# A change to a kernel

A Trainium2 kernel in raw Bass. Each change is traced through the code before it is run; then its result is given, and at the end why.

## The inputs

From the reference program:

~~~python
D_MODEL = 1024
BATCH = 1
SEQ = 1024
DEPTH = 1
CHUNK = 64
HEAD_DIM = 64
D_MIX = D_MODEL
ROPE_THETA = 10000.0
NORM_EPS = 1e-6
SUBLN_EPS = 1e-5
NEG_INF = -1e30
SWA_WIDTH = D_MIX // 2
SWA_HEADS = SWA_WIDTH // HEAD_DIM
SWA_KV_HEADS = 2
SWA_GROUP = SWA_HEADS // SWA_KV_HEADS
SWA_WINDOW = 128
SWA_WINDOW_CHUNKS = SWA_WINDOW // CHUNK
DIFF_WIDTH = D_MIX - SWA_WIDTH
DIFF_HEADS = DIFF_WIDTH // (2 * HEAD_DIM)
Q_BLOCK = 128
Q_A = SWA_HEADS * HEAD_DIM
K_A = SWA_KV_HEADS * HEAD_DIM
V_A = SWA_KV_HEADS * HEAD_DIM
G_A = SWA_WIDTH
Q_B = DIFF_HEADS * 2 * HEAD_DIM
K_B = DIFF_HEADS * 2 * HEAD_DIM
V_B = DIFF_HEADS * 2 * HEAD_DIM
G_B = DIFF_WIDTH
IN_COLS = [Q_A, K_A, V_A, G_A, Q_B, K_B, V_B, G_B]
SPLITS = [int(v) for v in np.cumsum(IN_COLS)[:-1]]
D_IN = int(sum(IN_COLS))
kernel_name = "hymba_swa_sink_diffattn_gated_trunk"
_drawn_inputs = setup_inputs
def setup_inputs(seed: int = 0) -> dict:
    key = jax.random.key(seed)
    ks = jax.random.split(key, 12)
    f32 = jnp.float32
    x = jax.random.normal(ks[0], (BATCH, SEQ, D_MODEL), f32)
    norm_w = 1.0 + 0.02 * jax.random.normal(ks[1], (DEPTH, D_MODEL), f32)
    w_in = jax.random.normal(ks[2], (DEPTH, D_MODEL, D_IN), f32) * D_MODEL ** -0.5
    sinks = 0.5 * jax.random.normal(ks[3], (DEPTH, SWA_HEADS), f32)
    lambda_q1 = 0.1 * jax.random.normal(ks[4], (DEPTH, HEAD_DIM), f32)
    lambda_k1 = 0.1 * jax.random.normal(ks[5], (DEPTH, HEAD_DIM), f32)
    lambda_q2 = 0.1 * jax.random.normal(ks[6], (DEPTH, HEAD_DIM), f32)
    lambda_k2 = 0.1 * jax.random.normal(ks[7], (DEPTH, HEAD_DIM), f32)
    subln_w = 1.0 + 0.02 * jax.random.normal(ks[8], (DEPTH, 2 * HEAD_DIM), f32)
    w_o = jax.random.normal(ks[9], (DEPTH, D_MIX, D_MODEL), f32) * D_MIX ** -0.5
    final_norm_w = 1.0 + 0.02 * jax.random.normal(ks[10], (D_MODEL,), f32)
    return {"x": x, "norm_w": norm_w, "w_in": w_in, "sinks": sinks,
            "lambda_q1": lambda_q1, "lambda_k1": lambda_k1,
            "lambda_q2": lambda_q2, "lambda_k2": lambda_k2,
            "subln_w": subln_w, "w_o": w_o, "final_norm_w": final_norm_w}
def setup_inputs(seed=0):
    import zlib
    import numpy as np
    out = dict(_drawn_inputs(seed))
    spreads = {}
    factors = {'norm_w': 3.843,
     'sinks': 64.0,
     'lambda_k1': 5.688,
     'lambda_q2': 6.038,
     'subln_w': 25.096,
     'final_norm_w': 8.493}
    for name, (base, spread) in spreads.items():
        noise = np.random.default_rng([zlib.crc32(name.encode()), seed]).standard_normal(out[name].shape)
        drawn = base * np.exp(spread * noise) if base else spread * noise
        out[name] = __import__('jax').numpy.asarray(drawn.astype(out[name].dtype))
    for name, factor in factors.items():
        out[name] = (out[name] * factor).astype(out[name].dtype)
    return out
~~~

## The kernel

This version passes the check below.

~~~python
from contextlib import ExitStack
import numpy as np
import concourse.bass as bass
from concourse import mybir
F32 = mybir.dt.float32
F32R = mybir.dt.float32r
ALU = mybir.AluOpType
ACT = mybir.ActivationFunctionType
AX_X = mybir.AxisListType.X
P = 128
S = 1024
D = 1024
HD = 64
KD = D // P
NS = S // P
HALF = 512
NEG = -1e30
CHUNK = 64
NB = 4
SCALE = HD ** -0.5
LAMBDA_INIT = 0.8 - 0.6
NORM_EPS = 1e-6
SUBLN_EPS = 1e-5
QA, KA, VA, GA, QB, KB, VB, GB = 0, 512, 640, 768, 1280, 1792, 2304, 2816
def weight_tiles():
    tiles = [("kb", 0), ("qb", 0), ("vb", 0)]
    for h, beside in zip(range(1, NB), (("va", 0), ("gb", 0), ("gb", 1))):
        tiles += [("kb", h), ("vb", h), ("qb", h), beside]
    tiles += [("qa", t) for t in range(4)] + [("ka", 0), ("gb", 2), ("gb", 3)] + [("ga", t) for t in range(4)]
    return tiles
TILES = weight_tiles()
NT = len(TILES)
STACKED = ("qb", "kb")
PROLOGUE = 4
WA = NB * NS
COLUMNS = {"qa": QA, "ka": KA, "va": VA, "ga": GA, "qb": QB, "kb": KB, "vb": VB, "gb": GB}
def make_plan():
    plan, waiting = [], []
    def project(half, a=0, b=3 * KD):
        plan.append(("proj", half, a, b))
    def after(half):
        plan.append(("copy", half))
        if half[1] == 1 and half[0] + 2 < NT:
            plan.append(("split", half[0] + 2))
        settle()
        waiting.append(half)
    def settle():
        for half in waiting:
            plan.append(("place", half))
            if TILES[half[0]][0] in STACKED:
                plan.append(("stack", half))
        waiting.clear()
    plan += [("xsquare", s) for s in range(3)] + [("xnorm", 0), ("split", 0)]
    for s in range(NS):
        plan += [("xsquare", s + 3)] if s + 3 < NS else []
        plan += [("xnorm", s + 1)] if s + 1 < NS else []
        plan += [("xturn", s)]
        plan += [("split", 1)] if s == 2 else []
        if s >= 3:
            half, a = [((0, 0), 0), ((0, 0), 12), ((1, 0), 0), ((1, 0), 12), ((0, 1), 0)][s - 3]
            project(half, a, 12 + a if s < NS - 1 else 24)
            if s != 3 and s != 5:
                after(half)
    plan += [("lambda",)]
    for half in ((1, 1), (2, 0), (2, 1)):
        project(half)
        after(half)
        if half == (2, 0):
            plan += [("scores", 0, 0), ("scores", 0, 1)]
    plan += [("softmax", 0)]
    fills = []
    for h in range(1, NB):
        n = 3 + 4 * (h - 1)
        fills += [[x] for x in ((n, 0), (n, 1), (n + 1, 0), (n + 1, 1), (n + 2, 0), (n + 3, 0), (n + 2, 1), (n + 3, 1))]
    n = 3 + 4 * (NB - 1)
    fills += [[(n + t, 0), (n + t, 1)] for t in range(4)]
    fills += [[(t, h)] for t in range(n + 4, NT) for h in range(2)]
    steps = WA + 2 * NS
    fills += [[] for _ in range(steps - len(fills))]
    windowed_gates = 0
    for w in range(steps):
        fill = fills[w]
        if fill:
            project(fill[0], 0, 12 if len(fill) == 1 else 24)
        if w + 1 < steps:
            plan += [("scores", w + 1, m) for m in range(2) if w + 1 < WA or m == (w + 1) % 2]
        if len(fill) == 2:
            after(fill[0])
        plan += [("turns", w)]
        if fill:
            project(fill[-1], 12 if len(fill) == 1 else 0, 24)
        if w + 1 < steps:
            plan += [("softmax", w + 1)]
        if fill:
            after(fill[-1])
        else:
            settle()
        plan += [("values", w)]
        if not fill and w >= WA:
            done = sum(st[0] == "split" for st in plan)
            plan += [("split", n) for n in range(done, min(done + 2, NT + KD))]
            ready = (w - WA + 1) // 2
            plan += [("gate", i) for i in range(windowed_gates, min(windowed_gates + 2, ready))]
            windowed_gates = min(windowed_gates + 2, ready)
    settle()
    plan += [("gate", i) for i in range(windowed_gates, NS)]
    done = sum(st[0] == "split" for st in plan)
    plan += [("split", n) for n in range(done, NT + KD)]
    plan += [("msplit", 0), ("msplit", 1)]
    for i in range(NS):
        plan += [("out", i), ("result", i)]
        plan += [("msplit", i + 2)] if i + 2 < NS else []
    return plan
PLAN = make_plan()
def build(nc, x, norm_w, w_in, sinks, lq1, lk1, lq2, lk2, subln_w, w_o, final_w, cos_t, sin_t, out):
    x_rows = x.rearrange("b (i p) d -> p (b i) d", p=P)
    out_rows = out.rearrange("b (i p) d -> p (b i) d", p=P)
    w_cols = w_in.rearrange("l (k p) c -> p (l k) c", p=P)
    with ExitStack() as ctx:
        def keep(name, shape, dt=F32):
            return ctx.enter_context(nc.sbuf_tensor(name, shape, dt))
        ident = keep("ident", [P, P])
        w_raw = keep("w_raw", [P, 2, KD, P])
        w_hi = keep("w_hi", [P, 2, KD, P], F32R)
        w_lo = keep("w_lo", [P, 2, KD, P], F32R)
        o_b = keep("o_b", [P, NB, NS, P])
        raw = keep("raw", [P, 2, HALF])
        swp = keep("swp", [P, 2, HALF])
        o_sq = keep("o_sq", [P, 4, P])
        minus_half = keep("minus_half", [P, 8])
        ss = keep("ss", [P, 6, 8])
        ms = keep("ms", [P, 6, 8])
        rstd = keep("rstd", [P, 6, 8])
        lam_in = keep("lam_in", [P, 4, HD])
        lam_s = keep("lam_s", [P, 8])
        lam_junk = keep("lam_junk", [P, 2, HD])
        neg_lam = keep("neg_lam", [P, 1])
        sub_w = keep("sub_w", [P, 1])
        sub_ws = keep("sub_ws", [P, 1])
        sink = keep("sink", [P, 8])
        neg_sink = keep("neg_sink", [P, 8])
        nmax = keep("nmax", [P, 2, 4])
        rsum = keep("rsum", [P, 2, 4])
        rinv = keep("rinv", [P, 2, 4])
        esink = keep("esink", [P, 2, 4])
        with ExitStack() as early:
            def first(name, shape, dt=F32):
                return early.enter_context(nc.sbuf_tensor(name, shape, dt))
            kb = first("kb", [P, 2, 2, S], F32R)
            qb = first("qb", [P, 2, 2, S], F32R)
            vb = first("vb", [P, 2, NS, P])
            qa = first("qa", [P, 4, S])
            va = first("va", [P, NS, P])
            pr = first("pr", [P, 2, S])
            at = first("at", [P, 2, S])
            aT = first("aT", [P, 2, HALF])
            cos = first("cos", [P, S])
            sin = first("sin", [P, S])
            xT_hi = first("xT_hi", [P, KD, S], F32R)
            xT_lo = first("xT_lo", [P, KD, S], F32R)
        with ExitStack() as tail:
            def last_of(name, shape, dt=F32):
                return tail.enter_context(nc.sbuf_tensor(name, shape, dt))
            ka = last_of("ka", [P, 2, S])
            mixA = last_of("mixA", [P, 4, S])
            gA = last_of("gA", [P, 4, S])
            mix_hi = last_of("mix_hi", [P, 2, KD, P], F32R)
            mix_lo = last_of("mix_lo", [P, 2, KD, P], F32R)
            x_again = last_of("x_again", [P, 2, D])
            y = last_of("y", [P, 2, D])
            res = last_of("res", [P, 2, D])
            fin_w = last_of("fin_w", [P, D])
            unused = last_of("unused", [P, D])
            wo_hi = last_of("wo_hi", [P, KD, D], F32R)
            wo_lo = last_of("wo_lo", [P, KD, D], F32R)
        x_in = o_b[:].rearrange("p h i e -> p (h i e)").rearrange("p (b d) -> p b d", d=D)
        mixB = o_b[:].rearrange("p h i e -> p h (i e)")
        norm_row = at[:, 1, :]
        at_a = at[:].rearrange("p b (h k) -> p b h k", h=4)
        pr_a = pr[:].rearrange("p b (h k) -> p b h k", h=4)
        def psum(name, shape):
            return ctx.enter_context(nc.psum_tensor(name, shape, F32))
        pS = psum("pS", [P, 2, 1024])
        pT = psum("pT", [P, 2, HALF])
        pO = psum("pO", [P, HALF])
        pP = psum("pP", [P, HALF])
        pS_a = pS[:].rearrange("p b (h k) -> p b h k", h=4)
        def sem(name):
            return ctx.enter_context(nc.semaphore(name))
        const_in = sem("const_in")
        norm_in = sem("norm_in")
        table_in = sem("table_in")
        x_in_s = [sem(f"x_in{b}") for b in range(4)]
        const_ok = sem("const_ok")
        lam_dot = sem("lam_dot")
        lam_exp = sem("lam_exp")
        x_ss = sem("x_ss")
        x_rstd = sem("x_rstd")
        x_norm = sem("x_norm")
        turn_ok = sem("turn_ok")
        turn_act = sem("turn_act")
        turn_dve = sem("turn_dve")
        xhi_ok = sem("xhi_ok")
        w_in_s = [sem(f"w_in{b}") for b in range(2)]
        w_hi_ok = sem("w_hi_ok")
        w_lo_ok = sem("w_lo_ok")
        proj_ok = sem("proj_ok")
        copy_ok = sem("copy_ok")
        gate_ok = sem("gate_ok")
        swap_s = [sem(f"swap{b}") for b in range(2)]
        rope_mul = sem("rope_mul")
        rope_ok = sem("rope_ok")
        stack_hi = sem("stack_hi")
        stack_lo = sem("stack_lo")
        stack_s = [sem(f"stack{b}") for b in range(2)]
        ka_zero = sem("ka_zero")
        scores_ok = [sem(f"scores_ok{m}") for m in range(2)]
        max_ok = [sem(f"max_ok{m}") for m in range(2)]
        exp_ok = [sem(f"exp_ok{m}") for m in range(2)]
        esink_ok = sem("esink_ok")
        at_ok = sem("at_ok")
        av_ok = sem("av_ok")
        o_copied = sem("o_copied")
        o_ss = sem("o_ss")
        o_rstd = sem("o_rstd")
        o_norm = sem("o_norm")
        mixa_ok = sem("mixa_ok")
        mhi_ok = sem("mhi_ok")
        mlo_ok = sem("mlo_ok")
        out_ok = sem("out_ok")
        y_ok = sem("y_ok")
        y_ss = sem("y_ss")
        y_rstd = sem("y_rstd")
        res_ok = sem("res_ok")
        x_again_s = [sem(f"x_again{b}") for b in range(2)]
        fin_in = sem("fin_in")
        stored = [sem(f"stored{b}") for b in range(2)]
        dve_chain = sem("dve_chain")
        pool_chain = sem("pool_chain")
        projs = [st[1] for st in PLAN if st[0] == "copy"]
        kind_of = [TILES[t][0] for t, _ in projs]
        number = {ph: n for n, ph in enumerate(projs)}
        n_attention = max(n for n, ph in enumerate(projs) if PLAN.index(("copy", ph)) < PLAN.index(("values", WA + 2 * NS - 1)))
        def count(n, kinds):
            return sum(k in kinds for k in kind_of[:n])
        ROTARY, VALUE, GATE = ("qa", "ka", "qb", "kb"), ("va", "vb"), ("ga", "gb")
        def bank_no(n):
            return n % 4 if n < PROLOGUE or n > n_attention else 4
        def bank(n):
            b = bank_no(n)
            return pP[:, :] if b == 4 else pS[:, b // 2, (b % 2) * HALF:(b % 2 + 1) * HALF]
        turns = []
        for st in PLAN:
            if st[0] == "xturn":
                turns += [("x", st[1], r) for r in range(2)]
            if st[0] == "place" and TILES[st[1][0]][0] in VALUE:
                turns.append(("v", st[1]))
            if st[0] == "place" and TILES[st[1][0]][0] == "gb":
                turns.append(("o", st[1]))
            if st[0] == "turns":
                w = st[1]
                n_turns = (w % NS + 4) // 4 if w < WA else (1 if w < WA + 2 else 2)
                turns += [("a", w, r) for r in range(n_turns)]
        turn_no = {t: n for n, t in enumerate(turns)}
        att_turns = [t for t in turns if t[0] == "a"]
        att_no = {t: n for n, t in enumerate(att_turns)}
        def turns_of(w):
            return [t for t in att_turns if t[1] == w]
        def turns_read(n, kinds):
            return sum(t[0] in kinds for t in turns[:n + 1])
        def wait_bank_free(pe, n):
            earlier = [j for j in range(n) if bank_no(j) == bank_no(n)]
            if earlier:
                pe.wait_ge(copy_ok, earlier[-1] + 1)
                if kind_of[earlier[-1]] in GATE:
                    pe.wait_ge(gate_ok, count(earlier[-1] + 1, GATE))
            if n > n_attention:
                pe.wait_ge(exp_ok[bank_no(n) // 2], WA + NS)
        def wait_stage_free(eng, n):
            if n < 2:
                return
            if kind_of[n - 2] == "gb":
                eng.wait_ge(turn_dve, turns_read(turn_no[("o", projs[n - 2])], ("x", "o")))
            elif kind_of[n - 2] == "ga":
                eng.wait_ge(gate_ok, count(n - 1, GATE))
            elif kind_of[n - 2] in VALUE:
                eng.wait_ge(turn_ok, turn_no[("v", projs[n - 2])] + 1)
            elif kind_of[n - 2] in STACKED:
                eng.wait_ge(stack_s[n % 2], stacked(n - 2))
            else:
                eng.wait_ge(rope_ok, count(n - 1, ROTARY))
        def swaps(n):
            return 64 * sum(kind_of[j] in ROTARY for j in range(n % 2, n + 1, 2))
        def stacked(n):
            return 16 * sum({"kb": 4, "qb": 8}.get(kind_of[j], 0) for j in range(n % 2, n + 1, 2))
        def tile_done(kind, j, half=1):
            return number[(TILES.index((kind, j)), half)] + 1
        def o_visit(w):
            return w // 4 if w < WA else NS + w - WA
        def visit(w):
            return w if w < WA else WA + (w - WA) // 2
        def o_stat(stat, v):
            return stat[:, 2 + v // 2, 4 * (v % 2):4 * (v % 2) + 4]
        def columns_a(i):
            return (P, P) if i == 0 else (CHUNK, P + CHUNK)
        block = ctx.enter_context(nc.Block())
        @block.sync
        def _(sp):
            def load_w(n):
                if n >= NT + KD:
                    return
                if n >= 2:
                    sp.wait_ge(w_hi_ok, n - 1)
                    sp.wait_ge(w_lo_ok, n - 1)
                b = n % 2
                if n >= NT:
                    e = n - NT
                    dst = w_raw[:, b].rearrange("p k c -> p (k c)")
                    for g in range(2):
                        r = g * 4 * HD + e * HD if e < 4 else e * P + g * HD
                        sp.dma_start(dst[g * HD:(g + 1) * HD], w_o[0, r:r + HD, :]).then_inc(w_in_s[b], 16)
                    return
                kind, j = TILES[n]
                for g in range(2):
                    if kind in ("qa", "ga"):
                        c = COLUMNS[kind] + g * 4 * HD + j * HD
                        sp.dma_start(w_raw[:, b, :, g * HD:(g + 1) * HD], w_cols[:, :, c:c + HD]).then_inc(w_in_s[b], 16)
                    else:
                        c = COLUMNS[kind] + j * P
                        k = slice(g * KD // 2, (g + 1) * KD // 2)
                        sp.dma_start(w_raw[:, b, k, :], w_cols[:, k, c:c + P]).then_inc(w_in_s[b], 16)
            sp.dma_start(x_in[:, 0, :], x_rows[:, 0, :]).then_inc(x_in_s[0], 16)
            sp.dma_start(norm_row, norm_w[0:1, :].broadcast_to([P, D])).then_inc(norm_in, 16)
            for b in range(1, 4):
                sp.dma_start(x_in[:, b, :], x_rows[:, b, :]).then_inc(x_in_s[b], 16)
            load_w(0)
            load_w(1)
            for dst, src in ((lam_in[:, 0], lq1[0:1, :].broadcast_to([P, HD])),
                             (lam_in[:, 1], lk1[0:1, :].broadcast_to([P, HD])),
                             (lam_in[:, 2], lq2[0:1, :].broadcast_to([P, HD])),
                             (lam_in[:, 3], lk2[0:1, :].broadcast_to([P, HD])),
                             (sub_w[:], subln_w.rearrange("l e -> e l")),
                             (sink[:], sinks[0:1, :].broadcast_to([P, 8]))):
                sp.dma_start(dst, src).then_inc(const_in, 16)
            sp.dma_start(cos[:], cos_t).then_inc(table_in, 16)
            sp.dma_start(sin[:], sin_t).then_inc(table_in, 16)
            for st in PLAN:
                if st[0] == "xturn" and st[1] + 4 < NS:
                    s = st[1] + 4
                    sp.wait_ge(turn_ok, 2 * st[1] + 2)
                    sp.dma_start(x_in[:, s % 4, :], x_rows[:, s, :]).then_inc(x_in_s[s % 4], 16)
                if st[0] == "split":
                    load_w(st[1] + 2)
                if st[0] == "copy" and TILES[st[1][0]][0] in ROTARY:
                    n = number[st[1]]
                    sp.wait_ge(copy_ok, n + 1)
                    for q in range(4):
                        to, fr = 32 * q, 32 * (q ^ 1)
                        sp.dma_start(swp[to:to + 32, n % 2, :], raw[fr:fr + 32, n % 2, :]).then_inc(swap_s[n % 2], 16)
                if st[0] == "stack":
                    (t, half), n = st[1], number[st[1]]
                    kind, j = TILES[t]
                    frames = slice(half * HALF, (half + 1) * HALF)
                    low, high = slice(0, HD), slice(HD, P)
                    hi, lo = swp[:, n % 2, :], raw[:, n % 2, :]
                    sp.wait_ge(stack_lo, count(n + 1, STACKED))
                    if kind == "kb":
                        if j >= 2:
                            for m in range(2):
                                sp.wait_ge(scores_ok[m], NS * (j - 1))
                        k = kb[:, j % 2].bitcast(F32)
                        copies = [(k[low, 0, frames], hi[low]), (k[high, 0, frames], lo[low]),
                                  (k[low, 1, frames], lo[high]), (k[high, 1, frames], hi[high])]
                    else:
                        if j >= 1:
                            for m in range(2):
                                sp.wait_ge(scores_ok[m], NS * (j - 1) + 4 * (half + 1))
                        q = qb[:].bitcast(F32)
                        copies = [(q[low, 0, 0, frames], hi[low]), (q[low, 1, 0, frames], lo[low]),
                                  (q[high, 0, 0, frames], lo[low]), (q[high, 1, 0, frames], hi[low]),
                                  (q[low, 0, 1, frames], lo[high]), (q[low, 1, 1, frames], hi[high]),
                                  (q[high, 0, 1, frames], hi[high]), (q[high, 1, 1, frames], lo[high])]
                    for dst, src in copies:
                        sp.dma_start(dst, src).then_inc(stack_s[n % 2], 16)
                if st == ("msplit", 0):
                    sp.wait_ge(rope_ok, count(len(projs), ROTARY))
                    sp.dma_start(fin_w[:], final_w.rearrange("(o d) -> o d", o=1).broadcast_to([P, D])).then_inc(fin_in, 16)
                    sp.wait_ge(av_ok, len(att_turns))
                    for b in range(2):
                        sp.dma_start(x_again[:, b, :], x_rows[:, b, :]).then_inc(x_again_s[b], 16)
                if st[0] == "result":
                    i = st[1]
                    sp.wait_ge(res_ok, i + 1)
                    sp.dma_start(out_rows[:, i, :], res[:, i % 2, :]).then_inc(stored[i % 2], 16)
                    if i + 2 < NS:
                        sp.dma_start(x_again[:, i % 2, :], x_rows[:, i + 2, :]).then_inc(x_again_s[i % 2], 16)
            for b in range(2):
                sp.wait_ge(stored[b], 16 * NS // 2)
        @block.tensor
        def _(pe):
            def turn(t, blocks):
                n = turn_no[t]
                if n >= 2 and turns[n - 2][0] in ("x", "o"):
                    pe.wait_ge(turn_dve, turns_read(n - 2, ("x", "o")))
                elif n >= 2:
                    pe.wait_ge(turn_act, turns_read(n - 2, ("a", "v")))
                for k, src in enumerate(blocks):
                    tr = pe.transpose(pT[:, n % 2, k * P:(k + 1) * P], src, ident[:])
                tr.then_inc(turn_ok, 1)
            pe.wait_ge(const_ok, 1)
            for st in PLAN:
                if st[0] == "xturn":
                    s = st[1]
                    pe.wait_ge(x_norm, s + 1)
                    for r in range(2):
                        turn(("x", s, r), [x_in[:, s % 4, (4 * r + k) * P:(4 * r + k + 1) * P] for k in range(4)])
                if st[0] == "proj":
                    (t, half), a, b = st[1:]
                    n = number[st[1]]
                    if a == 0:
                        if half == 0:
                            pe.wait_ge(w_hi_ok, t + 1)
                            pe.wait_ge(w_lo_ok, t + 1)
                        if t == 0:
                            pe.wait_ge(turn_dve, NS * (half + 1))
                        wait_bank_free(pe, n)
                    frames = slice(half * HALF, (half + 1) * HALF)
                    for q in range(a, b):
                        k, part = q // 3, q % 3
                        w = (w_hi, w_hi, w_lo)[part][:, t % 2, k, :]
                        xt = (xT_hi, xT_lo, xT_hi)[part][:, k, frames]
                        mm = pe.matmul(bank(n), w, xt, start=(q == 0), stop=(q == 3 * KD - 1))
                    if b == 3 * KD:
                        mm.then_inc(proj_ok, 1)
                if st[0] == "place" and TILES[st[1][0]][0] in VALUE:
                    n = number[st[1]]
                    pe.wait_ge(copy_ok, n + 1)
                    turn(("v", st[1]), [raw[:, n % 2, k * P:(k + 1) * P] for k in range(4)])
                if st[0] == "place" and TILES[st[1][0]][0] == "gb":
                    t, half = st[1]
                    h = TILES[t][1]
                    pe.wait_ge(o_norm, 2 * h + half + 1)
                    turn(("o", st[1]), [o_b[:, h, 4 * half + k, :] for k in range(4)])
                if st[0] == "scores" and st[1] < WA:
                    w, m = st[1:]
                    h, i = w // NS, w % NS
                    if i in (0, NS // 2) and m == 0:
                        for kind in ("kb", "qb"):
                            n = tile_done(kind, h, 2 * i // NS) - 1
                            pe.wait_ge(stack_s[n % 2], stacked(n))
                    if w == 0:
                        pe.wait_ge(copy_ok, PROLOGUE)
                    else:
                        pe.wait_ge(exp_ok[m], w)
                    keys = (i + 1) * P
                    for c in range(0, keys, HALF):
                        e = min(keys, c + HALF)
                        for v in range(2):
                            mm = pe.matmul(pS[:, m, c:e], qb[:, v, m, i * P:(i + 1) * P], kb[:, h % 2, m, c:e],
                                           start=(v == 0), stop=(v == 1))
                    mm.then_inc(scores_ok[m], 1)
                if st[0] == "scores" and st[1] >= WA:
                    w, m = st[1:]
                    i = (w - WA) // 2
                    if i == 0:
                        pe.wait_ge(rope_ok, count(tile_done("ka", 0), ROTARY))
                    pe.wait_ge(exp_ok[m], visit(w))
                    c, nk = columns_a(i)
                    for t in range(4):
                        mm = pe.matmul(pS_a[:, m, t, c:c + nk], qa[:, t, i * P:(i + 1) * P],
                                       ka[:, m, (i + 1) * P - nk:(i + 1) * P], start=True, stop=True)
                    mm.then_inc(scores_ok[m], 1)
                if st[0] == "turns":
                    w = st[1]
                    pe.wait_ge(at_ok, w + 1)
                    for t in turns_of(w):
                        if w < WA:
                            turn(t, [at[:, w % 2, k * P:(k + 1) * P]
                                     for k in range(4 * t[2], min(4 * t[2] + 4, w % NS + 1))])
                        else:
                            c = (t[2] if w >= WA + 2 else 1) * P
                            turn(t, [at_a[:, w % 2, hh, c:c + P] for hh in range(4)])
                if st[0] == "values":
                    w = st[1]
                    if o_visit(w) >= 1 and (w >= WA or w % 4 == 0):
                        pe.wait_ge(o_copied, o_visit(w))
                    for t in turns_of(w):
                        pe.wait_ge(turn_act, turns_read(turn_no[t], ("a", "v")))
                        src = aT[:, att_no[t] % 2, :]
                        if w < WA:
                            h, i = w // NS, w % NS
                            if i in (0, 4) and t[2] == 0:
                                v = ("v", (TILES.index(("vb", h)), i // 4))
                                pe.wait_ge(turn_act, turns_read(turn_no[v], ("a", "v")))
                            for k in range(4 * t[2], min(4 * t[2] + 4, i + 1)):
                                mm = pe.matmul(pO[:, (i % 4) * P:(i % 4 + 1) * P], src[:, (k % 4) * P:(k % 4 + 1) * P],
                                               vb[:, h % 2, k, :], start=(k == 0), stop=(k == i))
                        else:
                            i = (w - WA) // 2
                            if i == 0:
                                v = ("v", (TILES.index(("va", 0)), 1))
                                pe.wait_ge(turn_act, turns_read(turn_no[v], ("a", "v")))
                            k = i - len(turns_of(w)) + 1 + t[2]
                            mm = pe.matmul(pO[:, :], va[:, k, :], src, start=(t is turns_of(w)[0]),
                                           stop=(t is turns_of(w)[-1]))
                        mm.then_inc(av_ok, 1)
                if st[0] == "out":
                    i = st[1]
                    b = i % 2
                    if i == 0:
                        for m in range(2):
                            pe.wait_ge(exp_ok[m], WA + NS)
                        pe.wait_ge(w_hi_ok, NT + KD)
                        pe.wait_ge(w_lo_ok, NT + KD)
                    if i >= 2:
                        pe.wait_ge(y_ok, i - 1)
                    pe.wait_ge(mlo_ok, i + 1)
                    for c in range(2):
                        cols = slice(c * HALF, (c + 1) * HALF)
                        for q in range(3 * KD):
                            k, part = q // 3, q % 3
                            mm = pe.matmul(pS[:, b, cols], (mix_hi, mix_hi, mix_lo)[part][:, b, k, :],
                                           (wo_hi, wo_lo, wo_hi)[part][:, k, cols], start=(q == 0), stop=(q == 3 * KD - 1))
                    mm.then_inc(out_ok, 1)
        @block.scalar
        def _(act):
            def copy(out_, in_, scale=1.0):
                return nc.scalar.activation(out_, in_, ACT.Copy, scale=scale)
            for st in PLAN:
                if st[0] == "lambda":
                    act.wait_ge(lam_dot, 2)
                    nc.scalar.activation(lam_s[:, 2:4], lam_s[:, 0:2], ACT.Exp).then_inc(lam_exp, 1)
                if st[0] == "xsquare":
                    s = st[1]
                    act.wait_ge(x_in_s[s % 4], 16 * (s // 4 + 1))
                    if s:
                        act.wait_ge(x_ss, s)
                    nc.scalar.activation(pr[:, 0, :], x_in[:, s % 4, :], ACT.Square,
                                         accum_out=ss[:, 0, s:s + 1]).then_inc(x_ss, 1)
                if st[0] == "xturn":
                    s = st[1]
                    for r in range(2):
                        n = turn_no[("x", s, r)]
                        act.wait_ge(turn_ok, n + 1)
                        copy(xT_hi[:, 4 * r:4 * r + 4, s * P:(s + 1) * P],
                             pT[:, n % 2, :].rearrange("p (k s) -> p k s", k=4)).then_inc(xhi_ok, 1)
                if st[0] == "split":
                    n = st[1]
                    act.wait_ge(w_in_s[n % 2], 32 * (n // 2 + 1))
                    if n < NT:
                        if n >= 2:
                            act.wait_ge(proj_ok, number[(n - 2, 1)] + 1)
                        copy(w_hi[:, n % 2], w_raw[:, n % 2]).then_inc(w_hi_ok, 1)
                    else:
                        if n == NT:
                            act.wait_ge(proj_ok, len(projs))
                        copy(wo_hi[:, n - NT, :], w_raw[:, n % 2].rearrange("p k c -> p (k c)")).then_inc(w_hi_ok, 1)
                if st[0] == "copy":
                    n = number[st[1]]
                    act.wait_ge(proj_ok, n + 1)
                    wait_stage_free(act, n)
                    if kind_of[n] in GATE:
                        nc.scalar.activation(raw[:, n % 2, :], bank(n), ACT.Tanh, scale=0.5).then_inc(copy_ok, 1)
                    else:
                        copy(raw[:, n % 2, :], bank(n), SCALE if kind_of[n][0] == "q" else 1.0).then_inc(copy_ok, 1)
                if st[0] == "stack":
                    n = number[st[1]]
                    act.wait_ge(rope_ok, count(n + 1, ROTARY))
                    copy(swp[:, n % 2, :].bitcast(F32R), raw[:, n % 2, :]).then_inc(stack_hi, 1)
                if st[0] == "place" and TILES[st[1][0]][0] in VALUE:
                    n = turn_no[("v", st[1])]
                    (t, half), j = st[1], TILES[st[1][0]][1]
                    act.wait_ge(turn_ok, n + 1)
                    if TILES[t][0] == "vb":
                        if j >= 2:
                            act.wait_ge(av_ok, sum(x_[1] < NS * (j - 1) for x_ in att_turns))
                        dst = vb[:, j % 2, 4 * half:4 * half + 4, :]
                    else:
                        dst = va[:, 4 * half:4 * half + 4, :]
                    copy(dst, pT[:, n % 2, :].rearrange("p (k s) -> p k s", k=4)).then_inc(turn_act, 1)
                if st[0] == "softmax":
                    w = st[1]
                    if w < WA:
                        keys = (w % NS + 1) * P
                        if w >= 1:
                            act.wait_ge(at_ok, w)
                        for m in range(2):
                            act.wait_ge(max_ok[m], w + 1)
                            nc.scalar.activation(pr[:, m, 0:keys], pS[:, m, 0:keys], ACT.Exp, bias=nmax[:, m, 0:1],
                                                 accum_out=rsum[:, m, 0:1]).then_inc(exp_ok[m], 1)
                    else:
                        m, i = w % 2, (w - WA) // 2
                        c, nk = columns_a(i)
                        act.wait_ge(at_ok, w if w < WA + 1 else w - 1)
                        act.wait_ge(max_ok[m], visit(w) + 1)
                        for t in range(4):
                            e = nc.scalar.activation(pr_a[:, m, t, c:c + nk], pS_a[:, m, t, c:c + nk], ACT.Exp,
                                                     bias=nmax[:, m, t:t + 1], accum_out=rsum[:, m, t:t + 1])
                        e.then_inc(exp_ok[m], 1)
                        nc.scalar.activation(esink[:, 1, :], esink[:, 0, :], ACT.Exp).then_inc(esink_ok, 1)
                if st[0] == "turns":
                    for t in turns_of(st[1]):
                        n, a = turn_no[t], att_no[t]
                        act.wait_ge(turn_ok, n + 1)
                        if a >= 2:
                            act.wait_ge(av_ok, a - 1)
                        width = P * min(4, st[1] % NS + 1 - 4 * t[2]) if st[1] < WA else HALF
                        copy(aT[:, a % 2, 0:width], pT[:, n % 2, 0:width]).then_inc(turn_act, 1)
                if st[0] == "values":
                    w = st[1]
                    if w >= WA or w % 4 == 3:
                        act.wait_ge(av_ok, att_no[turns_of(w)[-1]] + 1)
                    if w < WA and w % 4 == 3:
                        h, i = w // NS, w % NS
                        if w >= 7:
                            act.wait_ge(o_ss, w // 4)
                        nc.scalar.activation(o_sq[:], pO[:].rearrange("p (k e) -> p k e", k=4), ACT.Square)
                        copy(o_b[:, h, i - 3:i + 1, :], pO[:].rearrange("p (k e) -> p k e", k=4)).then_inc(o_copied, 1)
                    if w >= WA:
                        i, r = (w - WA) // 2, slice((w % 2) * HD, (w % 2 + 1) * HD)
                        copy(mixA[r, :, i * P:(i + 1) * P], pO[r, :].rearrange("p (k e) -> p k e", k=4)).then_inc(o_copied, 1)
                if st[0] == "msplit":
                    i = st[1]
                    if i == 0:
                        act.wait_ge(av_ok, len(att_turns))
                        act.wait_ge(turn_dve, turns_read(len(turns) - 1, ("x", "o")))
                    act.wait_ge(mixa_ok, i + 1)
                    if i >= 2:
                        act.wait_ge(out_ok, i - 1)
                    copy(mix_hi[:, i % 2, 0:4, :], mixA[:, :, i * P:(i + 1) * P])
                    copy(mix_hi[:, i % 2, 4:8, :], mixB[:, :, i * P:(i + 1) * P]).then_inc(mhi_ok, 1)
                if st[0] == "result":
                    i = st[1]
                    act.wait_ge(y_ok, i + 1)
                    if i >= 2:
                        act.wait_ge(stored[i % 2], 16 * (i // 2))
                    nc.scalar.activation(res[:, i % 2, :], y[:, i % 2, :], ACT.Square,
                                         accum_out=ss[:, 1, i:i + 1]).then_inc(y_ss, 1)
        @block.vector
        def _(dve):
            chain = [0]
            def link(ins):
                chain[0] += 1
                ins.then_inc(dve_chain, 1)
                dve.wait_ge(dve_chain, chain[0])
            for st in PLAN:
                if st[0] == "lambda":
                    dve.wait_ge(const_in, 16 * 6)
                    for j in range(2):
                        nc.vector.tensor_tensor_reduce(out=lam_junk[:, j], in0=lam_in[:, 2 * j], in1=lam_in[:, 2 * j + 1], scale=1.0,
                                                       scalar=0.0, op0=ALU.mult, op1=ALU.add,
                                                       accum_out=lam_s[:, j:j + 1]).then_inc(lam_dot, 1)
                    link(nc.vector.tensor_scalar(neg_sink[:], sink[:], -1.0, None, ALU.mult))
                    link(nc.vector.tensor_scalar(sub_ws[:], sub_w[:], (1.0 - LAMBDA_INIT) * 0.5, None, ALU.mult))
                    dve.wait_ge(lam_exp, 1)
                    link(nc.vector.tensor_tensor(lam_s[:, 4:5], lam_s[:, 2:3], lam_s[:, 3:4], ALU.subtract))
                    link(nc.vector.tensor_scalar(neg_lam[:], lam_s[:, 4:5], -1.0, -LAMBDA_INIT, ALU.mult, ALU.add))
                if st[0] == "xnorm":
                    s = st[1]
                    if s == 0:
                        dve.wait_ge(norm_in, 16)
                    dve.wait_ge(x_rstd, s + 1)
                    nc.vector.scalar_tensor_tensor(out=x_in[:, s % 4, :], in0=x_in[:, s % 4, :], scalar=rstd[:, 0, s:s + 1],
                                                   in1=norm_row, op0=ALU.mult, op1=ALU.mult).then_inc(x_norm, 1)
                if st[0] == "xturn":
                    s = st[1]
                    for r in range(2):
                        n = turn_no[("x", s, r)]
                        dve.wait_ge(xhi_ok, 2 * s + r + 1)
                        hi = xT_hi[:, 4 * r:4 * r + 4, s * P:(s + 1) * P]
                        nc.vector.tensor_tensor(xT_lo[:, 4 * r:4 * r + 4, s * P:(s + 1) * P],
                                                pT[:, n % 2, :].rearrange("p (k s) -> p k s", k=4),
                                                hi.bitcast(F32), ALU.subtract).then_inc(turn_dve, 1)
                if st[0] == "copy" and TILES[st[1][0]][0] in GATE:
                    n = number[st[1]]
                    dve.wait_ge(copy_ok, n + 1)
                    (t, half), j = st[1], TILES[st[1][0]][1]
                    if TILES[t][0] == "ga":
                        dve.wait_ge(av_ok, sum(x_[1] < WA for x_ in att_turns))
                        dst = gA[:, j, half * HALF:(half + 1) * HALF]
                    else:
                        dst = swp[:, n % 2, :]
                    nc.vector.scalar_tensor_tensor(out=dst, in0=raw[:, n % 2, :], scalar=1.0, in1=bank(n),
                                                   op0=ALU.add, op1=ALU.mult).then_inc(gate_ok, 1)
                if st[0] == "place":
                    (t, half), n = st[1], number[st[1]]
                    kind, j = TILES[t]
                    frames = slice(half * HALF, (half + 1) * HALF)
                    if kind in ROTARY:
                        dve.wait_ge(rope_mul, count(n + 1, ROTARY))
                        if kind in STACKED:
                            places = [(slice(0, P), raw[:, n % 2, :])]
                        elif kind == "qa":
                            places = [(slice(0, P), qa[:, j, frames])]
                        else:
                            half_rows = [slice(m * HD, (m + 1) * HD) for m in range(2)]
                            places = [(r, ka[r, m, frames]) for m, r in enumerate(half_rows)]
                            dve.wait_ge(ka_zero, 1)
                        for rows, dst in places:
                            sum_ = nc.vector.tensor_tensor(dst, raw[rows, n % 2, :], swp[rows, n % 2, :], ALU.add)
                        sum_.then_inc(rope_ok, 1)
                    if kind == "gb":
                        tn = turn_no[("o", st[1])]
                        dve.wait_ge(turn_ok, tn + 1)
                        dve.wait_ge(gate_ok, count(n + 1, GATE))
                        nc.vector.scalar_tensor_tensor(out=mixB[:, j, frames], in0=pT[:, tn % 2, :], scalar=sub_ws[:, 0:1],
                                                       in1=swp[:, n % 2, :], op0=ALU.mult,
                                                       op1=ALU.mult).then_inc(turn_dve, 1)
                if st[0] == "stack":
                    n = number[st[1]]
                    dve.wait_ge(stack_hi, count(n + 1, STACKED))
                    nc.vector.tensor_tensor(raw[:, n % 2, :].bitcast(F32R), raw[:, n % 2, :], swp[:, n % 2, :],
                                            ALU.subtract).then_inc(stack_lo, 1)
                if st[0] == "gate":
                    i = st[1]
                    dve.wait_ge(o_copied, NS + 2 * i + 2)
                    dve.wait_ge(gate_ok, count(len(projs), GATE))
                    rows = mixA[:, :, i * P:(i + 1) * P]
                    nc.vector.scalar_tensor_tensor(out=rows, in0=rows, scalar=0.5, in1=gA[:, :, i * P:(i + 1) * P],
                                                   op0=ALU.mult, op1=ALU.mult).then_inc(mixa_ok, 1)
                if st[0] == "softmax" and st[1] < WA:
                    w = st[1]
                    keys = (w % NS + 1) * P
                    for m in range(2):
                        dve.wait_ge(scores_ok[m], w + 1)
                        link(nc.vector.memset(pS[0:CHUNK, m, keys - CHUNK:keys], NEG))
                        nc.vector.tensor_reduce(nmax[:, m, 0:1], pS[:, m, 0:keys], AX_X, ALU.max,
                                                negate=True).then_inc(max_ok[m], 1)
                    for m in range(2):
                        dve.wait_ge(exp_ok[m], w + 1)
                    link(nc.vector.reciprocal(rinv[:, :, 0:1], rsum[:, :, 0:1]))
                    link(nc.vector.tensor_scalar(rinv[:, 1, 1:2], rinv[:, 1, 0:1], neg_lam[:, 0:1], None, ALU.mult))
                    link(nc.vector.tensor_scalar(pr[:, 1, 0:keys], pr[:, 1, 0:keys], rinv[:, 1, 1:2], None, ALU.mult))
                    if w >= 2:
                        dve.wait_ge(turn_ok, turn_no[turns_of(w - 2)[-1]] + 1)
                    nc.vector.scalar_tensor_tensor(out=at[:, w % 2, 0:keys], in0=pr[:, 0, 0:keys], scalar=rinv[:, 0, 0:1],
                                                   in1=pr[:, 1, 0:keys], op0=ALU.mult, op1=ALU.add).then_inc(at_ok, 1)
                if st[0] == "softmax" and st[1] >= WA:
                    w = st[1]
                    m, i = w % 2, (w - WA) // 2
                    c, nk = columns_a(i)
                    dve.wait_ge(scores_ok[m], visit(w) + 1)
                    link(nc.vector.memset(pS_a[0:CHUNK, m, :, 3 * CHUNK:4 * CHUNK], NEG))
                    if i > 0:
                        link(nc.vector.memset(pS_a[CHUNK:P, m, :, CHUNK:2 * CHUNK], NEG))
                    link(nc.vector.tensor_reduce(nmax[:, m, :], pS_a[:, m, :, c:c + nk], AX_X, ALU.max, negate=True))
                    link(nc.vector.tensor_tensor(nmax[:, m, :], nmax[:, m, :], neg_sink[:, 4 * m:4 * m + 4], ALU.min))
                    nc.vector.tensor_tensor(esink[:, 0, :], nmax[:, m, :], neg_sink[:, 4 * m:4 * m + 4],
                                            ALU.subtract).then_inc(max_ok[m], 1)
                    dve.wait_ge(exp_ok[m], visit(w) + 1)
                    dve.wait_ge(esink_ok, w - WA + 1)
                    link(nc.vector.tensor_tensor(rsum[:, m, :], rsum[:, m, :], esink[:, 1, :], ALU.add))
                    link(nc.vector.reciprocal(rinv[:, m, :], rsum[:, m, :]))
                    dve.wait_ge(turn_ok, turn_no[turns_of(w - 2)[-1]] + 1)
                    if w < WA + 2:
                        nc.vector.memset(at_a[:, m, :, 0:CHUNK], 0.0)
                    nc.vector.tensor_tensor(at_a[:, m, :, c:c + nk], pr_a[:, m, :, c:c + nk],
                                            rinv[:, m, :].unsqueeze(2).broadcast_to([P, 4, nk]), ALU.mult).then_inc(at_ok, 1)
                if st[0] == "values" and st[1] < WA and st[1] % 4 == 3:
                    v = o_visit(st[1])
                    dve.wait_ge(o_copied, v + 1)
                    nc.vector.tensor_reduce(o_stat(ss, v), o_sq[:], AX_X, ALU.add).then_inc(o_ss, 1)
                if st[0] == "values" and st[1] % 4 == 0 and 4 <= st[1] <= WA:
                    v = o_visit(st[1]) - 1 if st[1] < WA else NS - 1
                    dve.wait_ge(o_rstd, v + 1)
                    rows = o_b[:, v // 2, 4 * (v % 2):4 * (v % 2) + 4, :]
                    nc.vector.tensor_tensor(rows, rows, o_stat(rstd, v).unsqueeze(2).broadcast_to([P, 4, P]),
                                            ALU.mult).then_inc(o_norm, 1)
                if st[0] == "msplit":
                    i = st[1]
                    dve.wait_ge(mhi_ok, i + 1)
                    for g, mix in enumerate((mixA, mixB)):
                        lo = nc.vector.tensor_tensor(mix_lo[:, i % 2, 4 * g:4 * g + 4, :], mix[:, :, i * P:(i + 1) * P],
                                                     mix_hi[:, i % 2, 4 * g:4 * g + 4, :].bitcast(F32), ALU.subtract)
                    lo.then_inc(mlo_ok, 1)
                if st[0] == "result":
                    i = st[1]
                    b = i % 2
                    if i == 0:
                        dve.wait_ge(fin_in, 16)
                    dve.wait_ge(out_ok, i + 1)
                    dve.wait_ge(x_again_s[b], 16 * (i // 2 + 1))
                    nc.vector.tensor_tensor(y[:, b, :], pS[:, b, :], x_again[:, b, :], ALU.add).then_inc(y_ok, 1)
                    dve.wait_ge(y_rstd, i + 1)
                    nc.vector.scalar_tensor_tensor(out=res[:, b, :], in0=y[:, b, :], scalar=rstd[:, 1, i:i + 1],
                                                   in1=fin_w[:], op0=ALU.mult, op1=ALU.mult).then_inc(res_ok, 1)
        @block.gpsimd
        def _(pool):
            chain = [0]
            def link(ins):
                chain[0] += 1
                ins.then_inc(pool_chain, 1)
                pool.wait_ge(pool_chain, chain[0])
            def inverse_root(stat, sums, scale, eps, done):
                mean, root = stat
                link(nc.gpsimd.tensor_scalar(mean, sums, scale, eps, ALU.mult, ALU.add))
                nc.gpsimd.tensor_tensor(root, mean, minus_half[:, 0:root.shape[1]], ALU.pow).then_inc(done, 1)
            link(nc.gpsimd.memset(minus_half[:], -0.5))
            link(nc.gpsimd.memset(ident[:], 0.0))
            nc.gpsimd.affine_select(out=ident[:], in_=ident[:], compare_op=ALU.not_equal, fill=1.0, base=0,
                                    pattern=[[-1, P]], channel_multiplier=1).then_inc(const_ok, 1)
            for st in PLAN:
                if st[0] == "xnorm":
                    s = st[1]
                    pool.wait_ge(x_ss, s + 1)
                    inverse_root((ms[:, 0, s:s + 1], rstd[:, 0, s:s + 1]), ss[:, 0, s:s + 1], 1.0 / D, NORM_EPS, x_rstd)
                if st[0] == "split":
                    n = st[1]
                    pool.wait_ge(w_hi_ok, n + 1)
                    if n < NT:
                        nc.gpsimd.tensor_tensor(w_lo[:, n % 2], w_raw[:, n % 2], w_hi[:, n % 2].bitcast(F32),
                                                ALU.subtract).then_inc(w_lo_ok, 1)
                    else:
                        nc.gpsimd.tensor_tensor(wo_lo[:, n - NT, :], w_raw[:, n % 2].rearrange("p k c -> p (k c)"),
                                                wo_hi[:, n - NT, :].bitcast(F32), ALU.subtract).then_inc(w_lo_ok, 1)
                if st[0] == "copy" and TILES[st[1][0]][0] in ROTARY:
                    n = number[st[1]]
                    half = st[1][1]
                    frames = slice(half * HALF, (half + 1) * HALF)
                    if n == 0:
                        pool.wait_ge(table_in, 32)
                    pool.wait_ge(swap_s[n % 2], swaps(n))
                    nc.gpsimd.tensor_tensor(raw[:, n % 2, :], raw[:, n % 2, :], cos[:, frames], ALU.mult)
                    nc.gpsimd.tensor_tensor(swp[:, n % 2, :], swp[:, n % 2, :], sin[:, frames],
                                            ALU.mult).then_inc(rope_mul, 1)
                if st == ("values", 3 * NS - 1):
                    for m in range(2):
                        pool.wait_ge(scores_ok[m], 3 * NS)
                    nc.gpsimd.memset(ka[:], 0.0).then_inc(ka_zero, 1)
                if st[0] == "values" and st[1] < WA and st[1] % 4 == 3:
                    v = o_visit(st[1])
                    pool.wait_ge(o_ss, v + 1)
                    inverse_root((o_stat(ms, v), o_stat(rstd, v)), o_stat(ss, v), 1.0 / P, SUBLN_EPS, o_rstd)
                if st[0] == "result":
                    i = st[1]
                    pool.wait_ge(y_ss, i + 1)
                    inverse_root((ms[:, 1, i:i + 1], rstd[:, 1, i:i + 1]), ss[:, 1, i:i + 1], 1.0 / D, NORM_EPS, y_rstd)
def rotary_tables():
    inv_freq = (1.0 / (np.float32(10000.0) ** (np.arange(0, HD, 2, dtype=np.float32) / np.float32(HD)))).astype(np.float32)
    freqs = np.arange(S, dtype=np.float32)[None, :] * inv_freq[:, None]
    c, s = np.cos(freqs.astype(np.float64)), np.sin(freqs.astype(np.float64))
    return (np.concatenate([c, c] * 2).astype(np.float32), np.concatenate([-s, s] * 2).astype(np.float32))
_INS = ["x", "norm_w", "w_in", "sinks", "lambda_q1", "lambda_k1", "lambda_q2", "lambda_k2", "subln_w", "w_o",
        "final_norm_w"]
def kernel(**inputs):
    import concourse.bacc as bacc
    from concourse.bass_utils import run_bass_kernel_spmd
    nc = bacc.Bacc("TRN2", target_bir_lowering=False, num_devices=1)
    arrays, args = {}, []
    cos_t, sin_t = rotary_tables()
    for name, a in [(n, inputs[n]) for n in _INS] + [("cos", cos_t), ("sin", sin_t)]:
        arrays[f"in_{name}"] = np.ascontiguousarray(a)
        args.append(nc.dram_tensor(f"in_{name}", arrays[f"in_{name}"].shape, F32, kind="ExternalInput").ap())
    args.append(nc.dram_tensor("out", (1, S, D), F32, kind="ExternalOutput").ap())
    build(nc, *args)
    r = run_bass_kernel_spmd(nc, [arrays], core_ids=[0])
    return r.results[0]["out"]
~~~

## The check

Each version is built for the chip and then run in the instruction-level simulator with its race detector on. The run must end, and the outputs must be finite and agree with the reference within bounds. A version can fail by a data race, a semaphore race, a deadlock, NaN or inf, wrong values, a read of memory that it has not written, or a refusal by the build. The simulator fills memory that was never written with NaN and refuses most reads of bytes that still belong to an earlier tile.

## Change 1, to the kernel above

~~~diff
--- before.py
+++ after.py
@@ -35,13 +35,17 @@
 WA = NB * NS
 COLUMNS = {"qa": QA, "ka": KA, "va": VA, "ga": GA, "qb": QB, "kb": KB, "vb": VB, "gb": GB}
 def make_plan():
-    plan, waiting = [], []
+    plan, waiting, loads = [], [], []
     def project(half, a=0, b=3 * KD):
         plan.append(("proj", half, a, b))
     def after(half):
+        for n in loads:
+            plan.append(("load", n + 2))
+        loads.clear()
         plan.append(("copy", half))
         if half[1] == 1 and half[0] + 2 < NT:
             plan.append(("split", half[0] + 2))
+            loads.append(half[0] + 2)
         settle()
         waiting.append(half)
     def settle():
@@ -50,18 +54,18 @@
             if TILES[half[0]][0] in STACKED:
                 plan.append(("stack", half))
         waiting.clear()
-    plan += [("xsquare", s) for s in range(3)] + [("xnorm", 0), ("split", 0)]
+    plan += [("xsquare", s) for s in range(3)] + [("xnorm", 0)]
     for s in range(NS):
         plan += [("xsquare", s + 3)] if s + 3 < NS else []
         plan += [("xnorm", s + 1)] if s + 1 < NS else []
         plan += [("xturn", s)]
-        plan += [("split", 1)] if s == 2 else []
+        plan += [("split", s - 2)] if s in (2, 3) else []
         if s >= 3:
             half, a = [((0, 0), 0), ((0, 0), 12), ((1, 0), 0), ((1, 0), 12), ((0, 1), 0)][s - 3]
             project(half, a, 12 + a if s < NS - 1 else 24)
             if s != 3 and s != 5:
                 after(half)
-    plan += [("lambda",)]
+    plan += [("load", 2), ("load", 3), ("lambda",)]
     for half in ((1, 1), (2, 0), (2, 1)):
         project(half)
         after(half)
@@ -98,14 +102,15 @@
         plan += [("values", w)]
         if not fill and w >= WA:
             done = sum(st[0] == "split" for st in plan)
-            plan += [("split", n) for n in range(done, min(done + 2, NT + KD))]
+            for n in range(done, min(done + 2, NT + KD)):
+                plan += [("split", n), ("load", n + 2)]
             ready = (w - WA + 1) // 2
             plan += [("gate", i) for i in range(windowed_gates, min(windowed_gates + 2, ready))]
             windowed_gates = min(windowed_gates + 2, ready)
-    settle()
     plan += [("gate", i) for i in range(windowed_gates, NS)]
     done = sum(st[0] == "split" for st in plan)
-    plan += [("split", n) for n in range(done, NT + KD)]
+    for n in range(done, NT + KD):
+        plan += [("split", n), ("load", n + 2)]
     plan += [("msplit", 0), ("msplit", 1)]
     for i in range(NS):
         plan += [("out", i), ("result", i)]
@@ -349,8 +354,8 @@
                     s = st[1] + 4
                     sp.wait_ge(turn_ok, 2 * st[1] + 2)
                     sp.dma_start(x_in[:, s % 4, :], x_rows[:, s, :]).then_inc(x_in_s[s % 4], 16)
-                if st[0] == "split":
-                    load_w(st[1] + 2)
+                if st[0] == "load":
+                    load_w(st[1])
                 if st[0] == "copy" and TILES[st[1][0]][0] in ROTARY:
                     n = number[st[1]]
                     sp.wait_ge(copy_ok, n + 1)
~~~

### Trace

1. The hunks, in order.
 - `make_plan` gains the list `loads`. `after(half)` first emits `("load", n + 2)` for each pending `n`, clears the list, and appends `half[0] + 2` after emitting a split. This touches only the plan order seen by SP.
 - The prologue drops `("split", 0)` before the row loop. `("split", s - 2)` now follows the turns at s = 2 and s = 3, so split 0 moves to s = 2 and split 1 to s = 3. This touches w_raw, w_hi, w_lo, w_hi_ok and w_lo_ok.
 - After the row loop, `("load", 2), ("load", 3)` come before `("lambda",)`.
 - The windowed tail and the final splits pair each `("split", n)` with `("load", n + 2)`. One `settle()` before the gates is removed.
 - SP runs `load_w(st[1])` on a "load" step instead of `load_w(st[1] + 2)` on a "split" step. This touches w_raw and w_in_s.

2. Sizes. `weight_tiles` gives 3 + 12 + 4 + 3 + 4 = 26 tiles, so NT = 26 and NT + KD = 34. TILES[0] = ("kb", 0), TILES[1] = ("qb", 0), TILES[2] = ("vb", 0). No buffer or shape changes, so no space sum is needed.

3. Are splits 0 and 1 still in time for the first projection? `project((0,0), 0, 12)` stands at s = 3, after `("split", 1)` at the same s. PE waits `w_hi_ok >= 1` and `w_lo_ok >= 1` for t = 0. ACT does split 0 after xturn 2, waiting `w_in_s[0] >= 32`, which the initial `load_w(0)` supplies with two DMAs of 16. PE also waits `turn_dve >= 8`, met after the turns of s = 0..3. For t = 1 at s = 5, w_hi_ok reaches 2 after split 1. Pool runs its splits in the same plan order. This place closes.

4. Does the removed `settle()` leave a half unplaced? `fills` has 24 + 4 + 14 = 42 entries, padded to 32 + 16 = 48. Steps 42 to 47 have no fill and take the `else: settle()` branch, so `waiting` empties at w = 42. The removed call had nothing left to emit.

5. Which loads are emitted, and is any missing or doubled? Loads 2 and 3 are explicit. The split of tile m, emitted by `after((m - 2, 1))`, queues load m + 2 for the next `after`. Split 2 therefore gives load 4, and split 25 (by tile 23) gives load 27, emitted at the next `after`, that of tile 24. The tail begins at split 26 with load 28, and `load_w` returns for n >= 34. Each of 2..33 occurs once. The set is complete; the order remains to be tested.

6. Order of the plan at the end of the row loop. The list indexed by `s - 3` gives:
 - s = 3: project (0,0) from 0 to 12, no `after`.
 - s = 4: project (0,0) from 12 to 24, then `after((0,0))`: copy (0,0); `waiting` becomes [(0,0)].
 - s = 5: project (1,0) from 0 to 12.
 - s = 6: project (1,0) from 12 to 24, then `after((1,0))`: copy (1,0), place (0,0), stack (0,0); `waiting` becomes [(1,0)].
 - s = 7: project (0,1) from 0 to 24, then `after((0,1))`: `loads` is empty, so no load; copy (0,1); since half[1] == 1 and 2 < 26, `("split", 2)`; `loads` = [2]; `settle()` emits place (1,0) and, as TILES[1] is "qb", which is in STACKED, `("stack", (1, 0))`.
 - After the loop: `("load", 2)`, `("load", 3)`, `("lambda",)`.
 The sequence is thus split 2, place (1,0), stack (1,0), load 2.

7. Question: does any engine stand in split 2 while SP needs it before reaching load 2? ACT at split 2 executes `act.wait_ge(w_in_s[n % 2], 32 * (n // 2 + 1))`, that is w_in_s[0] >= 64. Only `load_w` increments w_in_s[0], by 32 per even tile. Before the plan loop SP issues `load_w(0)` and `load_w(1)`, so w_in_s[0] stands at 32. The other 32 come from load 2.

8. What SP must pass first. Its row reloads at xturn 0..3 wait turn_ok 2, 4, 6, 8 and are met by PE. The rotary copies wait copy_ok 1, 2 and 3; number[(0,1)] = 2, and ACT makes copy (0,1) before split 2, so copy_ok reaches 3. Stack (0,0) waits stack_lo >= 1: ACT's stack (0,0) precedes split 2 in its program, so stack_hi reaches 1 and DVE answers. Then comes stack (1,0): `sp.wait_ge(stack_lo, count(n + 1, STACKED))` with n = 1. Halves 0 and 1 are kb and qb, so the value is 2.

9. Who raises stack_lo to 2? DVE on stack (1,0), after `dve.wait_ge(stack_hi, count(n + 1, STACKED))` = 2. Who raises stack_hi to 2? ACT on stack (1,0), by `copy(swp[:, n % 2, :].bitcast(F32R), raw[:, n % 2, :]).then_inc(stack_hi, 1)`. In ACT's stream that stands after split 2. The Trainium skill's overview says each engine has its own instruction stream and program counter, and the engines meet only through semaphores. ACT, halted at the wait in split 2, never reaches the stack copy.

10. The circle closes. ACT waits for w_in_s[0] = 64, which needs load 2 on SP. SP waits for stack_lo = 2, which needs DVE. DVE waits for stack_hi = 2, which needs ACT past split 2. No timing enters, since the values follow from program order. In the kernel before the change, load 2 was issued at the early `("split", 0)` on SP, ahead of any stack wait.

11. Could something earlier break? The reload `load_w(2)` would wait `w_hi_ok >= 1` and `w_lo_ok >= 1`, both already met, so it is not part of the circle. Before the halt, ordering of w_raw, w_hi, raw and swp is unchanged: splits 0 and 1 have the same waits, and copy (0,1) reuses raw slot 0 only after `stack_s[0]` reaches `stacked(0)` = 64, which stack (0,0) on SP issues in time. No new race, NaN or illegal operand appears ahead of the halt.

12. Remaining places. A load delayed to the next `after` is ahead of that call's `split`, so split 4 in `after((2,1))` has load 4 from `after((2,0))` behind it. The tail pairs are issued two ahead of their split. The fault sits only at load 2, whose explicit position lies behind the stack of (1,0).

13. Weighing: the wait circle of ACT, SP and DVE at split 2 and stack (1,0) is met on every schedule, early in the run, before any output is written. The forecast is a deadlock.

Verdict before the run: it deadlocks (chance of passing: 3 in 100).

### Result

The version deadlocked.

~~~text
DeadlockException: Deadlock detected!
simulate(): machine quiescent with 24 timeline(s) still parked — deadlock:
  core 0 I-3559: parked on SemWait { wait: SyncWait { sync_type: semaphore, id: 117, ant_name: Some("w_in0"), wait_mode: sem_ge_imm, wait_value: Some(64), wait_reg: None }, receive_overhead_ns: 4 }
  core 0 I-4528: parked on SemWait { wait: SyncWait { sync_type: semaphore, id: 128, ant_name: Some("stack_hi"), wait_mode: sem_ge_imm, wait_value: Some(2), wait_reg: None }, receive_overhead_ns: 7 }
  core 0 I-5722: parked on SemWait { wait: SyncWait { sync_type: semaphore, id: 119, ant_name: Some("w_hi_ok"), wait_mode: sem_ge_imm, wait_value: Some(3), wait_reg: None }, receive_overhead_ns: 35 }
[cut]
~~~

## Trying a fix

Steps 7 to 10 found this circle: w_in0 at 64 is ACT's split 2, stack_hi at 2 is DVE's stack (1,0). The w_hi_ok wait for 3 follows from it, on Pool or PE. The cut part likely holds SP's stack_lo wait. Load 2 must precede that stack.

~~~diff
--- before.py
+++ after.py
@@ -36,5 +36,5 @@
 COLUMNS = {"qa": QA, "ka": KA, "va": VA, "ga": GA, "qb": QB, "kb": KB, "vb": VB, "gb": GB}
 def make_plan():
-    plan, waiting, loads = [], [], []
+    plan, waiting, loads = [], [], [0, 1]
     def project(half, a=0, b=3 * KD):
         plan.append(("proj", half, a, b))
@@ -66,5 +66,5 @@
             if s != 3 and s != 5:
                 after(half)
-    plan += [("load", 2), ("load", 3), ("lambda",)]
+    plan += [("lambda",)]
     for half in ((1, 1), (2, 0), (2, 1)):
         project(half)
~~~

The first `after`, at s = 4, now emits loads 2 and 3 ahead of copy (0,0) and every stack. Their waits need only splits 0 and 1, which stand at s = 2 and s = 3 and use the initial loads. Each load from 2 to 33 still occurs once and stands before its split. The w_in_s increments follow the earlier waits through w_hi_ok. The remaining risk is a fault later in the run that the deadlock hid. Chance of passing: 93 in 100.

The patched version passed the check.

The pass bears out that load 2 stood too late in SP's stream, and the check found no second fault behind the deadlock; the patched version was not run on a chip. The patch cures the circle and gives up the late position of both loads. By the plan, load 3 already stood before its split and was no part of the circle, and no run tested whether its move was necessary. That SP waits on `stack_lo` was a guess at left-out lines, which the code bears out.

## Why change 1 failed

A load has to stand, in SP's stream, ahead of every wait that depends on an engine parked for that load. The rule comes from the program order within each engine and from `load_w` being the only source of `w_in_s`. Before the change, SP reached load 2 at the early `("split", 0)`, ahead of both stack steps.

By the code, a chip would hang too (not run).

The trace in hindsight. The forecast was right, and steps 6 to 10 decided it: plan order, then the count, then the circle.

Step 12 is false where it says "load 4 from after((2,0))". The first `after` following split 2 is `after((1, 1))`, which emits load 4; `after((2, 0))` emits load 5. Its finding that load 2 alone is at fault stands. The patched version moves load 3 as well and keeps the positions of loads 4 and later.

To carry over. When a plan step that issues a DMA is split off from the step that consumes it, check on the issuing queue that no wait ahead of the DMA depends on an engine already parked for that DMA's semaphore. Trace each engine's own stream through the shared plan to see it.
